# A change to a kernel

A Trainium2 kernel in raw Bass. Each change is traced through the code before it is run; then its result is given, and at the end why.

## The inputs

From the reference program:

~~~python
D_MODEL = 1024
BATCH = 1
SEQ = 1024
DEPTH = 2
CHUNK = 64
N_EVEN = (DEPTH + 1) // 2
N_ODD = DEPTH // 2
RMS_EPS = 1e-6
L2_EPS = 1e-6
F32 = jnp.float32
BRANCH_WIDTH = D_MODEL // 2
MIX_WIDTH = 2 * BRANCH_WIDTH
GDN_HEAD_DIM = 128
GDN_HEADS = BRANCH_WIDTH // GDN_HEAD_DIM
GDN_CONV = 4
SWA_HEAD_DIM = 64
SWA_Q_HEADS = BRANCH_WIDTH // SWA_HEAD_DIM
SWA_KV_HEADS = SWA_Q_HEADS // 4
SWA_KV_WIDTH = SWA_KV_HEADS * SWA_HEAD_DIM
SWA_WINDOW = 128
SWA_WINDOW_CHUNKS = SWA_WINDOW // CHUNK
REL_BUCKETS = 32
REL_MAX_DIST = SWA_WINDOW
S5_GROUP = 16
S5_GROUPS = BRANCH_WIDTH // S5_GROUP
S5_STATE = 64
RWKV_HEAD_DIM = 64
RWKV_HEADS = BRANCH_WIDTH // RWKV_HEAD_DIM
RWKV_DECAY_LORA = 64
RWKV_A_LORA = 64
RWKV_GN_EPS = 64e-5
RWKV_SHIFT_WIDTH = 3 * BRANCH_WIDTH + RWKV_DECAY_LORA + RWKV_A_LORA
EVEN_SIZES = (3 * BRANCH_WIDTH, GDN_HEADS, GDN_HEADS, BRANCH_WIDTH, BRANCH_WIDTH, SWA_KV_WIDTH, SWA_KV_WIDTH, BRANCH_WIDTH)
EVEN_COLS = sum(EVEN_SIZES)
~~~

The reference program's inputs, by name, type and shape:

~~~text
x: float32 [1, 1024, 1024]
even_norm: float32 [1, 1024]
even_w_in: float32 [1, 1024, 3336]
gdn_conv_w: float32 [1, 4, 1536]
gdn_a_log: float32 [1, 4]
gdn_dt_bias: float32 [1, 4]
gdn_out_norm: float32 [1, 128]
swa_q_norm: float32 [1, 64]
swa_k_norm: float32 [1, 64]
swa_sinks: float32 [1, 8]
even_w_out: float32 [1, 1024, 1024]
rel_bias: float32 [32, 8]
odd_norm: float32 [1, 1024]
odd_w_in: float32 [1, 1024, 3200]
s5_lambda_re: float32 [1, 32, 64]
s5_lambda_im: float32 [1, 32, 64]
s5_log_step: float32 [1, 32]
s5_b_re: float32 [1, 32, 64, 16]
s5_b_im: float32 [1, 32, 64, 16]
s5_c_re: float32 [1, 32, 16, 64]
s5_c_im: float32 [1, 32, 16, 64]
s5_d: float32 [1, 512]
s5_w_glu: float32 [1, 512, 1024]
rwkv_mu: float32 [1, 1664]
rwkv_w0: float32 [1, 512]
rwkv_w2: float32 [1, 64, 512]
rwkv_a0: float32 [1, 512]
rwkv_a2: float32 [1, 64, 512]
rwkv_k_k: float32 [1, 512]
rwkv_k_a: float32 [1, 512]
rwkv_r_k: float32 [1, 8, 64]
rwkv_ln_w: float32 [1, 512]
rwkv_ln_b: float32 [1, 512]
odd_w_out: float32 [1, 1024, 1024]
~~~

## The kernel

This version passes the check below. Parts that the changes do not touch are left out, as marked.

~~~python
from contextlib import ExitStack
import math
import numpy as np
import concourse.bass as bass
from concourse import mybir
F32 = mybir.dt.float32
F32R = mybir.dt.float32r
I32 = mybir.dt.int32
ALU = mybir.AluOpType
ACT = mybir.ActivationFunctionType
AX = mybir.AxisListType.X
D, T, P = 1024, 1024, 128
KT = D // P
NT = T // P
W = D // 2
WB = W // P
HG = 4
RMS_EPS, L2_EPS, GN_EPS = 1e-6, 1e-6, 64e-5
EVEN = dict(q=0, k=W, v=2 * W, beta=3 * W, za=3 * W + 2 * HG, qb=4 * W + 2 * HG, kb=5 * W + 2 * HG,
            vb=5 * W + 2 * HG + P, zb=5 * W + 2 * HG + 2 * P)
EVEN_COLS = 6 * W + 2 * HG + 2 * P
ODD = dict(u=0, zc=W, r=2 * W, k=3 * W, v=4 * W, wa=5 * W, zd=5 * W + P)
ODD_COLS = 6 * W + P
NEG = -1.0e30
C_ID, C_ONE, C_ONE2 = 0, 128, 256
C_UT0 = C_M4 = 384
C_HOT = 896
C_START = C_HOT + 192
# ... lines 29 to 35 stand in the diff
    c[:, C_ID:C_ID + P] = j == i
    c[:, C_ONE:C_ONE + P] = 1
# ... lines 38 to 42 left out
    half, exact = 16, 8
# ... lines 44 to 46 left out
    c[bucket, C_HOT + np.arange(191)] = 1
    c[:, C_START:C_START + T] = np.arange(T) % P != 0
    c[:, C_SUM + 31] = 1
    c[:64, C_SUM2 + 31] = 1
# ... lines 51 to 64 stand in the diff
        self.base = -(-nc.sbuf_base // 64) * 64
# ... lines 66 to 85 stand in the diff
        if len(shape) == 2:
            v = v.rearrange("p (a b) -> p a b", b=shape[1])
        return v
    def at(self, col, shape, rows=(0, P)):
        n = int(np.prod(shape))
        (lo, area), = [(lo, area) for lo, hi, area in self.areas if lo <= col and col + n <= hi]
        v = area[rows[0]:rows[1], col - lo:col - lo + n]
        if len(shape) == 1:
            return v
        names = "abcd"[:len(shape)]
        return v.rearrange(f"p ({' '.join(names)}) -> p {' '.join(names)}", **{x: s for x, s in zip(names[1:], shape[1:])})
A_CST = 0
A_MISC = 3200
A_BIG = 4224
A_F = [20608 + 4096 * i for i in range(7)]
A_T = 49280
GDN_INVERT = dict(blocks=A_F[3], lanes=A_F[3] + 1024, inverse=A_F[3] + 2048, corner=A_F[3] + 3072, products=A_F[4])
# ... lines 103 to 106 left out
        self.eng, self.sem, self.n = eng, sem, 0
# ... lines 108 to 111 left out
def bc(ap, n):
    p, a = ap.shape
    return ap.rearrange("p (a o) -> p a o", o=1).to_broadcast([p, a, n])
# ... lines 115 to 118 left out
def norm_transpose(co, tag, src, gain, ahead, constants_in=None):
# ... lines 120 to 123 left out
    tmp = [co.at(A_T + 1024 + 512 * i, (4, P)) for i in range(4)]
# ... lines 125 to 128 left out
    gained, summed, squared, rooted, inverted, scaled, turned, gained_x, high, low_even, low_odd, one_hot = (
# ... lines 130 to 132 left out
    with nc.Block() as block:
# ... lines 134 to 144 left out
        def _(act):
# ... lines 146 to 154 left out
            for i in range(NT):
# ... lines 156 to 158 left out
                nc.scalar.activation(sd[:, i:i + 1], ss[:, i:i + 1], ACT.Sqrt).then_inc(rooted, 1)
                if i:
                    high_part(2 * i - 2)
                    high_part(2 * i - 1)
            high_part(2 * NT - 2)
# ... lines 164 to 170 stand in the diff
                dve.wait_ge(turned, n + 1)
                if n >= 4:
                    dve.wait_ge((low_even, low_odd)[n % 2], n // 2 - 1)
                nc.vector.tensor_tensor(tmp[n % 4], co.ps[:, n % 8, :].rearrange("p (k t) -> p k t", t=P),
                                        bc(gn[:, 4 * (n % 2):4 * (n % 2) + 4], P), ALU.mult).then_inc(gained_x, 1)
            def low_part(n):
                dve.wait_ge(high, n + 1)
                nc.vector.tensor_tensor(part(xl, n), tmp[n % 4], part(xh, n).bitcast(F32), ALU.subtract).then_inc(low_odd, 1)
# ... lines 179 to 197 left out
        def _(pool):
            for n in range(0, 2 * NT, 2):
                pool.wait_ge(high, n + 1)
                nc.gpsimd.tensor_tensor(part(xl, n), tmp[n % 4], part(xh, n).bitcast(F32), ALU.subtract).then_inc(low_even, 1)
# ... lines 202 to 217 left out
def project_ahead(co, tag, w, blocks, small=None):
    co.weights_in = [co.sem(f"{tag}_w{i}") for i in range(3)]
    co.small_in = co.sem(f"{tag}_small_in")
# ... lines 221 to 224 left out
def project(co, tag, w, blocks, conv_w=None, small=None, mu=None, also=None):
# ... lines 226 to 230 left out
    RAW = T + 4
    raw = [co.at(A_T + RAW * i, (RAW,)) for i in range(2)]
    tmp = [co.at(A_F[5] + 7168, (T,)), co.at(A_T + 2 * RAW, (T,))]
# ... lines 234 to 240 left out
    cw_in, cw_half, high, low, small_high, small_low, multiplied, evacuated, convolved, tanhed, finished, small_done, small_taken, small_turned, small_out, pads, dch = (
# ... lines 242 to 245 left out
    for n, (_, kind, _) in enumerate(blocks):
# ... lines 247 to 251 left out
    with nc.Block() as block:
# ... lines 253 to 300 left out
        def _(act):
# ... lines 302 to 317 left out
            for n, (_, kind, dst) in enumerate(blocks):
# ... lines 319 to 325 left out
                nc.scalar.activation(out.rearrange("p (h t) -> p h t", h=2), co.ps[:, 2 * (n % 2):2 * (n % 2) + 2, :], ACT.Copy,
                                     scale=0.5 if kind == "gate" else 1.0).then_inc(evacuated, 1)
# ... lines 328 to 348 left out
        def _(dve):
# ... lines 350 to 357 left out
            for n, (_, kind, dst) in enumerate(blocks):
# ... lines 359 to 365 left out
                if kind == "conv":
# ... lines 367 to 371 left out
                    nc.vector.scalar_tensor_tensor(dst, x[:, 1:1 + T], cw[:, c, 0:1], dst, ALU.mult, ALU.add).then_inc(convolved, 1)
                if n in post_no:
                    dve.wait_ge(tanhed, post_no[n] + 1)
                    y = x[:, 4:4 + T] if kind == "gate" else dst
# ... lines 376 to 389 stand in the diff
    hs = [slice(512 * h, 512 * h + 512) for h in range(2)]
    gates = [n for n, item in enumerate(items) if item[3] is not None]
    with nc.Block() as block:
        if fetch or ahead:
            @block.sync
            def _(sp):
                for dst, src, sem in ahead:
                    sp.dma_start(dst, src).then_inc(sem, 16)
                for dst, src in fetch:
                    sp.dma_start(dst, src).then_inc(fetched, 16)
                if fetch:
                    sp.wait_ge(fetched, 16 * len(fetch))
        @block.scalar
        def _(act):
            for n, item in enumerate(items):
                if n >= 3:
# ... lines 406 to 416 stand in the diff
        def _(pool):
# ... lines 418 to 426 stand in the diff
        def _(pe):
# ... lines 428 to 456 stand in the diff
                    dve.wait_ge(gated, gates.index(n) + 1)
                v = x.rearrange("p (h t) -> p h t", h=2)
                nc.vector.scalar_tensor_tensor(v, v, gain, co.ps[:, 2 + 2 * (n % 3):4 + 2 * (n % 3), :], ALU.mult, ALU.mult).then_inc(normed, 1)
def strided(ap, at, *dims):
    return bass.AP(ap.tensor, ap.offset + at, [list(ap.ap[0])] + [list(d) for d in dims])
def diagonal_blocks(nc, dst, store, first, b):
    rows = slice(32 * b, 32 * b + 32)
    return nc.scalar.activation(dst[rows, first:first + 4, :], store[rows, first:first + 4, 32 * b:32 * b + 32], ACT.Copy)
# ... lines 465 to 480 stand in the diff
        def _(pool):
            nc.gpsimd.memset(v, 0.0).then_inc(cleared, 1)
            pool.wait_ge(cleared, 1)
            nc.gpsimd.memset(strided(v, 0, (B + 1, B)), 1.0).then_inc(cleared, 1)
            pool.wait_ge(x_ready, 1)
            nc.gpsimd.memset(x11[0:32, :, 32:64], 0.0).then_inc(zeroed, 1)
        @block.vector
        def _(dve):
            link = Chain(dve, chain)
            tt, reduce = nc.vector.tensor_tensor, nc.vector.tensor_reduce
            link(nc.vector.transpose(strided(ub, 0, (1, B), (B, B)), strided(dc, 0, (1, B), (B, M))))
            dve.wait_ge(cleared, 2)
            s = H * (B + 1)
            link(nc.vector.tensor_scalar(strided(v, 14 * B + 15, (s, 2), (1, 1)), strided(ub, 14 * B + 15, (s, 2), (1, 1)), -1.0, None, ALU.mult))
            for i in range(13, -1, -1):
                n = 15 - i
# ... lines 497 to 537 stand in the diff
        @block.tensor
        def _(pe):
            mm = lambda out, lhs, rhs: nc.tensor.matmul(out, lhs, rhs, start=True, stop=True)
# ... lines 541 to 552 stand in the diff
                    mm(bank(quarter[0], 4 + h, 32)[:, i, :], ym[quarter[1], m, :], vm[quarter[1], m, :])
                    mm(bank(quarter[2], 6 + h, 32)[:, i, :], ym[quarter[3], m, :], vm[quarter[3], m, :])
                    last = mm(bank(quarter[1], h, 32)[:, i, :], vm[quarter[1], m, :], ym[quarter[1], m, :])
                last.then_inc(z_made, 1)
            pe.wait_ge(x_placed, 2)
            pe.wait_ge(zeroed, 1)
            for g in range(4):
                pe.wait_ge(x10_out, g // 2 + 1)
# ... lines 561 to 572 left out
def gdn_gates(co, a_log, dt_bias):
    nc = co.nc
    m = A_MISC
    N = NT * HG
# ... lines 577 to 582 left out
    loaded, on_act, on_dve, on_pe, dch = (co.sem(f"gate_{x}") for x in ("loaded", "on_act", "on_dve", "on_pe", "dch"))
    with nc.Block() as block:
        @block.sync
        def _(sp):
            sp.dma_start(dtb, dt_bias.rearrange("(o h) -> o h", o=1).to_broadcast([P, HG])).then_inc(loaded, 16)
            sp.dma_start(alog, a_log.rearrange("(o h) -> o h", o=1).to_broadcast([P, HG])).then_inc(loaded, 16)
# ... lines 589 to 622 left out
        def _(pe):
            pe.wait_ge(on_dve, 3)
            nc.tensor.matmul(co.ps[:, 0, 0:N], co.at(A_CST + C_UT0, (P,)), g, start=True, stop=True).then_inc(on_pe, 1)
            nc.tensor.matmul(co.ps[:, 1, 0:N], co.at(A_CST + C_ONE, (P,)), g, start=True, stop=True).then_inc(on_pe, 1)
# ... lines 627 to 636 left out
    bank = lambda b: co.ps[:, b, :].rearrange("p (h t) -> p h t", h=HG)
    gbank = lambda c: bank(2 if c % 2 == 0 else 6)
    blocks = co.at(GDN_INVERT["blocks"], (NT * HG, 32))
    cumulated, products, clipped, decayed, grown, masked, qkd, n_made, q_scaled, turned, k_out, v_out, sliced, dch = (
        co.sem(f"gdn_{x}") for x in ("cumulated", "products", "clipped", "decayed", "grown", "masked", "qkd", "n_made", "q_scaled", "turned", "k_out", "v_out", "sliced", "dch"))
# ... lines 642 to 735 left out
def gdn_state(co):
# ... lines 737 to 740 left out
    S, R, VN = (co.at(A_T + 512 * i, (HG, P)) for i in range(3))
    bank = lambda b, pair: co.ps[:, 2 * b + pair, 0:256].rearrange("p (h t) -> p h t", h=2)
    zeroed, ks, resid, vn_made, vn_out, outs, o_out, updated = (
        co.sem(f"gds_{x}") for x in ("zeroed", "ks", "resid", "vn_made", "vn_out", "outs", "o_out", "updated"))
    with nc.Block() as block:
        @block.gpsimd
        def _(pool):
            nc.gpsimd.memset(S, 0.0).then_inc(zeroed, 1)
# ... lines 749 to 814 left out
    qh, kd, vw, bias, bias0 = swa_views(co)
# ... lines 816 to 818 left out
    hot = co.at(A_CST + C_HOT, (192,), (0, 32))
# ... lines 820 to 844 left out
        def _(pool):
            nc.gpsimd.memset(kd[:, :, 0:64], 0.0).then_inc(padded, 1)
            nc.gpsimd.memset(vbp[:, 0:64], 0.0).then_inc(padded, 1)
        @block.tensor
        def _(pe):
            pe.wait_ge(tabled, 16)
            last = nc.tensor.matmul(co.ps[0:heads, 0, 0:192], rb, hot, start=True, stop=True)
            last.then_inc(hotted, 1)
            pe.wait_ge(padded, 2)
            for n in range(NC):
                last = nc.tensor.transpose(co.ps[:, 2 + n // 4, (n % 4) * P:(n % 4 + 1) * P], vbp[:, 64 * n:64 * n + P], co.at(A_CST + C_ID, (P,)))
            last.then_inc(turned, 1)
        @block.scalar
        def _(act):
            move(act, (2, 3))
            for h in range(2):
                act.dma_start(sink[64 * h:64 * h + 64, :], sinks.rearrange("(o b h) -> h o b", o=1, h=2)[h].to_broadcast([64, WB])).then_inc(moved, 16)
            act.wait_ge(turned, 1)
            nc.scalar.activation(vw.rearrange("p (b n) d -> p b (n d)", b=4), co.ps[:, 2:6, :], ACT.Copy).then_inc(vout, 1)
        @block.vector
        def _(dve):
            dve.wait_ge(hotted, 1)
            nc.vector.tensor_copy(table, co.ps[0:heads, 0, 0:192]).then_inc(tabulated, 1)
            dve.wait_ge(biased, 32)
            nc.vector.memset(bias0[:, :, 0:64], NEG)
            nc.vector.tensor_copy(bias0[:, :, 64:P], bias[:, :, 64:P]).then_inc(out1, 1)
# ... lines 871 to 874 left out
    bias = co.at(A_BIG + 8192 + 2176 + 2048, (WB, P))
    bias0 = co.at(A_BIG + 8192 + 2176 + 2048 + 512, (WB, P))
    return qh, kd, vw, bias, bias0
def swa_attend(co, zb):
    nc = co.nc
    qh, kd, vw, bias, bias0 = swa_views(co)
# ... lines 881 to 887 left out
    scored, maxed, inverted, shifted, powered, normed, turned, pt_out, mixed, gated, dch = (
        co.sem(f"swa_{x}") for x in ("scored", "maxed", "inverted", "shifted", "powered", "normed", "turned", "pt_out", "mixed", "gated", "dch"))
# ... lines 890 to 892 left out
    with nc.Block() as block:
# ... lines 894 to 972 left out
        def _(act):
# ... lines 974 to 978 left out
            for n in range(steps):
# ... lines 980 to 983 left out
                for c in range(C):
                    act.wait_ge(turned, C * n + c + 1)
                    nc.scalar.activation(pt[n % 2][:, WB * c:WB * c + WB, :], banks(4)[:, WB * c:WB * c + WB, :], ACT.Copy).then_inc(pt_out, 1)
def project_out(co, tag, w, mixed, hi_at, lo_at, res, dst, stored, ahead=None):
    nc = co.nc
    mh, ml = ([co.rounded(f"{tag}_{n}{k}", at[k], (T,)) for k in range(KT)] for n, at in (("mh", hi_at), ("ml", lo_at)))
# ... lines 990 to 995 stand in the diff
    with nc.Block() as block:
        @block.sync
        def _(sp):
            for k in range(KT):
# ... lines 1000 to 1014 left out
        def _(act):
            for k in range(KT):
                nc.scalar.activation(mh[k], mixed[k], ACT.Copy).then_inc(high_m, 1)
                act.wait_ge(loaded[k % 3], 16 * (k // 3 + 1))
                nc.scalar.activation(wh[:, k, :], wr[k % 3], ACT.Copy).then_inc(high_w, 1)
        @block.gpsimd
        def _(pool):
# ... lines 1022 to 1027 stand in the diff
                for k in range(KT):
                    if g == 0:
                        pe.wait_ge(low_m, k + 1)
                        pe.wait_ge(low_w, k + 1)
                    for i in range(4):
# ... lines 1033 to 1035 left out
                        for h in range(2):
                            hs = slice(h * 512, (h + 1) * 512)
# ... lines 1038 to 1041 left out
        def _(dve):
            for k in range(KT):
                dve.wait_ge(high_w, k + 1)
                nc.vector.tensor_tensor(wl[:, k, :], wr[k % 3], wh[:, k, :].bitcast(F32), ALU.subtract).then_inc(low_w, 1)
            for t in range(NT):
# ... lines 1047 to 1052 stand in the diff
    co.xt = [co.rounded(f"xt_{n}", A_BIG + 8192 * i, (KT, T)) for i, n in enumerate(("hi", "lo"))]
    co.w_parts = [[co.rounded(f"w_{n}{i}", A_F[5] + 3072 + 2048 * m + 1024 * i, (KT, P)) for i in range(2)] for m, n in enumerate(("hi", "lo"))]
    co.small_parts = [co.rounded(f"wsmall_{n}", A_MISC + 704 + 64 * i, (KT, 8)) for i, n in enumerate(("hi", "lo"))]
    co.row_parts = [co.rounded(f"rows_{n}", A_T + 1024 * i, (T,)) for i, n in enumerate(("hi", "lo"))]
    co.hot_r = co.rounded("one_hot", A_MISC + 832, (32,))
    co.pairs_r = co.rounded("pairs", A_T + 3072, (5, P))
    co.eps_at = {RMS_EPS: A_MISC + 568, GN_EPS: A_MISC + 569, 128 * L2_EPS: A_MISC + 570, 64 * RMS_EPS: A_MISC + 571}
    with nc.Block() as block:
        @block.sync
        def _(sp):
            sp.dma_start(co.at(A_CST, (C_ALL,)), cst).then_inc(co.constants_in, 16)
        @block.gpsimd
        def _(pool):
            for eps, col in co.eps_at.items():
                nc.gpsimd.memset(co.at(col, (1,)), eps).then_inc(set_, 1)
def even_layer(co, a, x, dst):
# ... lines 1069 to 1072 left out
    blocks = [(EVEN["q"] + P * b, "conv", q[b]) for b in range(WB)]
# ... lines 1074 to 1092 left out
    swa_attend(co, co.at(A_F[6], (WB, T)))
    gdn_gates(co, a["gdn_a_log"][0], a["gdn_dt_bias"][0])
# ... lines 1095 to 1105 stand in the diff
TP1 = 6.28125
TP2 = float(np.float32(np.floor((TWO_PI - TP1) * 2 ** 21) / 2 ** 21))
# ... lines 1108 to 1110 left out
    tt = nc.vector.tensor_tensor
# ... lines 1112 to 1117 left out
class S5:
    def __init__(self, co):
        B = A_BIG
# ... lines 1121 to 1136 left out
def s5_ahead(co, a):
    lre, lim, ls = (S5(co).small(i) for i in range(3))
    co.s5_loaded = co.sem("s5_loaded")
    loads = [(lre, a["s5_lambda_re"][0].rearrange("(a g) p -> g p a", g=2)), (lim, a["s5_lambda_im"][0].rearrange("(a g) p -> g p a", g=2))]
    loads += [(ls[64 * g:64 * g + 64, :], a["s5_log_step"][0].rearrange("(o a g) -> g o a", o=1, g=2)[g].to_broadcast([64, NPAIR])) for g in range(2)]
    return [(dst, src, co.s5_loaded) for dst, src in loads]
def s5_tables(co, a, u, u5, fetch):
    nc = co.nc
# ... lines 1145 to 1155 stand in the diff
            for b in range(WB):
                sp.wait_ge(u_turned, b + 1)
                sp.dma_start(u5[b * P:(b + 1) * P, :, :], u2[:, b, :, :]).then_inc(u_stored, 16)
            for dst, src in fetch:
                sp.dma_start(dst, src).then_inc(fetched, 16)
            sp.wait_ge(u_stored, 16 * WB)
            sp.wait_ge(on_dve, 6)
            for j in range(SC8):
                sp.dma_start(s.us[16 * j:16 * j + 16, :, :], u5[:, j, :].rearrange("(g c) n -> c g n", c=SCH)).then_inc(co.s5_u_in, 16)
# ... lines 1165 to 1201 left out
        def _(dve):
# ... lines 1203 to 1234 left out
            tmp = [co.at(A_BIG + 4096, (NPAIR, SCH)), co.at(A_BIG + 4096 + 256, (NPAIR, SCH))]
# ... lines 1236 to 1263 left out
            dve.wait_ge(on_dve, 5)
            nc.vector.memset(t1, 0.0).then_inc(on_dve, 1)
# ... lines 1266 to 1269 left out
                link(nc.vector.tensor_copy(u0, n0))
                link(nc.vector.tensor_copy(u1, n1))
# ... lines 1272 to 1278 stand in the diff
        @block.vector
        def _(dve):
            link = Chain(dve, dch)
# ... lines 1282 to 1290 left out
        def _(pool):
            nc.gpsimd.memset(s.toep, 0.0).then_inc(zeroed, 1)
        @block.tensor
        def _(pe):
            for n in range(4):
                for m in range(4):
                    for g in range(2):
                        a, rows = 4 * n + m, slice(64 * g, 64 * g + 64)
# ... lines 1299 to 1303 left out
        def _(act):
            kst = s.kst.rearrange("p (n m g) t -> p n m g t", n=4, g=2)
            for n in range(4):
                act.wait_ge(made, n + 1)
                for g in range(2):
                    nc.scalar.activation(kst[:, n, :, g, :], co.ps[0:SCH, 2 * n + g, :].rearrange("p (m t) -> p m t", m=4), ACT.Copy).then_inc(taken, 1)
        @block.sync
        def _(sp):
            sp.wait_ge(zeroed, 1)
            sp.wait_ge(taken, 8)
            for j in range(SC8):
                sp.dma_start(s.toep[16 * j:16 * j + 16, :, 16 * j:P], s.kst[:, :, 0:P - 16 * j]).then_inc(placed, 16)
def s5_scan(co, y5):
    nc = co.nc
    s = S5(co)
# ... lines 1319 to 1326 stand in the diff
            for n in range(4):
                for i in range(2):
# ... lines 1329 to 1335 left out
            for n in range(4):
                pe.wait_ge(ready, n + 1)
                for g in range(2):
                    for m in range(4):
                        a, rows = 4 * n + m, slice(64 * g, 64 * g + 64)
# ... lines 1341 to 1371 left out
        def _(act):
            us = s.us.rearrange("p (n m g) t -> p n m g t", n=4, g=2)
            for n in range(4):
                for g in range(2):
                    act.wait_ge(made, 2 * n + g + 1)
                    nc.scalar.activation(us[:, n, :, g, :], co.ps[:, 4 * g + n, :].rearrange("p (m t) -> p m t", m=4), ACT.Copy).then_inc(taken, 1)
        @block.sync
        def _(sp):
            sp.wait_ge(taken, 8)
# ... lines 1381 to 1386 stand in the diff
    u = co.at(A_BIG + 4096, (WB, T))
    wg = co.at(A_BIG + 8192, (WB, 2 * W))
# ... lines 1389 to 1391 left out
    loaded, cubed, tanhed, gelu, made_a, tanh_b, gated, dch = (
        co.sem(f"glu_{x}") for x in ("loaded", "cubed", "tanhed", "gelu", "made", "tanh_b", "gated", "dch"))
    block_loaded, wloaded = ([co.sem(f"glu_{n}{b}") for b in range(WB)] for n in ("loaded", "wloaded"))
    ahead_in = co.sem("glu_ahead")
    with nc.Block() as block:
# ... lines 1397 to 1407 left out
        def _(dve):
# ... lines 1409 to 1414 left out
            for b in range(WB):
                dve.wait_ge(block_loaded[b], 32)
                yb, ub = y[:, b, :], u[:, b, :]
# ... lines 1418 to 1467 left out
        self.scale = co.at(m + 640, (2, NT))
# ... lines 1469 to 1487 left out
        def _(act):
            nc.scalar.activation(x.wa[0:64, :], x.wa[0:64, :], ACT.Tanh).then_inc(done, 1)
        @block.vector
        def _(dve):
            nc.vector.tensor_scalar(x.cols["w0"], x.cols["w0"], 0.5, None, ALU.mult).then_inc(hd, 1)
            nc.vector.tensor_scalar(x.cols["a0"], x.cols["a0"], 0.5, None, ALU.mult).then_inc(hd, 1)
            nc.vector.tensor_scalar(x.cols["omka"], x.cols["k_a"], -1.0, 1.0, ALU.mult, ALU.add).then_inc(hd, 1)
# ... lines 1495 to 1498 left out
    made, tanhed, formed, rk, bonus, bout, dch = (co.sem(f"r7f{half}_{y}") for y in ("made", "tanhed", "formed", "rk", "bonus", "bout", "dch"))
# ... lines 1500 to 1515 left out
        def _(act):
            for j in range(2):
                act.wait_ge(made, j + 1)
                for part, (out, bias) in enumerate(((x.lw[j], "w0"), (x.b[:, j, :], "a0"))):
                    nc.scalar.activation(out, co.ps[:, 4 * j + 2 * part:4 * j + 2 * part + 2, :].rearrange("p h t -> p (h t)"), ACT.Tanh, bias=c_(bias, j), scale=0.5).then_inc(tanhed, 1)
# ... lines 1521 to 1539 left out
    centred, shifted, expd, sc, scd, dch = (co.sem(f"r7d{half}_{y}") for y in ("centred", "shifted", "expd", "sc", "scd", "dch"))
# ... lines 1541 to 1544 left out
        link = Chain(dve, dch)
        tt = nc.vector.tensor_tensor
# ... lines 1547 to 1573 left out
        def _(pool):
            for j in range(2):
                nc.gpsimd.tensor_tensor(x.b[:, j, :], x.b[:, j, :], x.kk[:, j, :], ALU.mult).then_inc(rated, 1)
        @block.vector
        def _(dve):
            tt = nc.vector.tensor_tensor
            for j in range(2):
                tt(x.r[:, j, :], x.r[:, j, :], e[j][0], ALU.mult).then_inc(used, 1)
                tt(x.k[:, j, :], x.k[:, j, :], e[j][1], ALU.mult).then_inc(used, 1)
                dve.wait_ge(rated, j + 1)
                tt(x.b[:, j, :], x.b[:, j, :], e[j][1], ALU.mult).then_inc(used, 1)
                tt(x.kk[:, j, :], x.kk[:, j, :], e[j][2], ALU.mult).then_inc(used, 1)
def r7_pairs(co, half):
    nc = co.nc
    x = R7(co, half)
    store = co.at(A_BIG, (NT * 4, 4, P))
    mask = co.at(A_CST + C_M4, (4, P)).bitcast(I32)
    blocks, n_st = co.at(R7_INVERT["blocks"], (NT * 4, 32)), store_slot(co, 1)
    zeroed, made, kept, sliced = (co.sem(f"r7p{half}_{y}") for y in ("zeroed", "made", "kept", "sliced"))
    with nc.Block() as block:
        @block.gpsimd
        def _(pool):
            for i in range(4):
                nc.gpsimd.memset(store[:, 8 * i + 4:8 * i + 8, :, :], 0.0).then_inc(zeroed, 1)
        @block.tensor
        def _(pe):
            for c in range(NT):
                ct = slice(c * P, (c + 1) * P)
                for h in range(4):
                    n = 4 * c + h
                    j, rows = h // 2, slice(64 * (h % 2), 64 * (h % 2) + 64)
# ... lines 1605 to 1611 left out
        def _(act):
            for c in range(NT):
                act.wait_ge(kept, 4 * c + 4)
                for b in range(4):
                    diagonal_blocks(nc, blocks, n_st, 4 * c, b).then_inc(sliced, 1)
        @block.vector
        def _(dve):
# ... lines 1619 to 1622 left out
            for n in range(4 * NT):
                dve.wait_ge(made, n + 1)
                nc.vector.copy_predicated(store[:, n, :, :], mask, co.ps[:, n % 8, :].rearrange("p (s t) -> p s t", s=4)).then_inc(kept, 1)
def r7_state(co, half, gates):
    nc = co.nc
    x = R7(co, half)
    store = co.at(A_BIG, (NT * 4, 4, P))
    ident = co.at(A_CST + C_ID, (P,))
    tok = [[co.at(A_T + 384 * (2 * j + i), (3, P)) for i in range(2)] for j in range(2)]
# ... lines 1632 to 1637 stand in the diff
    gates_in = co.sem(f"r7s{half}_gates_in")
    with nc.Block() as block:
        @block.sync
        def _(sp):
            for j in range(2):
                sp.dma_start(x.zd[:, j, :], gates[WB + x.b0 + j]).then_inc(gates_in, 16)
            sp.wait_ge(gates_in, 32)
        @block.gpsimd
# ... lines 1646 to 1651 stand in the diff
            def turn(c):
# ... lines 1653 to 1713 left out
        def _(act):
# ... lines 1715 to 1721 left out
            for c in range(NT):
                if c + 1 < NT:
                    take(c + 1)
                for j in range(2):
# ... lines 1726 to 1729 left out
                    nc.scalar.activation(SA[j], bank(2, j), ACT.Copy, scale=-1.0).then_inc(sa_out, 1)
# ... lines 1731 to 1736 stand in the diff
    y = x.kk.rearrange("p j (g v) -> p (j g) v", v=64)
    sq = co.at(A_BIG, (32, 64))
# ... lines 1739 to 1741 left out
    summed, rooted, normed, turned, mapped, done, dch = (co.sem(f"r7n{half}_{y_}") for y_ in ("summed", "rooted", "normed", "turned", "mapped", "done", "dch"))
# ... lines 1743 to 1747 left out
            def _(sp):
                for dst, src in ahead:
                    sp.dma_start(dst, src).then_inc(loaded, 16)
                sp.wait_ge(loaded, 16 * len(ahead))
# ... lines 1752 to 1767 left out
        def _(act):
            act.wait_ge(summed, 1)
            nc.scalar.activation(rs, var, ACT.Sqrt, bias=co.at(co.eps_at[GN_EPS], (1,)), scale=1.0 / 64).then_inc(rooted, 1)
            for j in range(2):
                act.wait_ge(turned, j + 1)
                nc.scalar.activation(yt[j], co.ps[:, 2 * j:2 * j + 2, :].rearrange("p h t -> p (h t)"), ACT.Identity, bias=c_("ln_b", j), scale=c_("ln_w", j)).then_inc(mapped, 1)
        @block.tensor
        def _(pe):
            pe.wait_ge(normed, 1)
            for j in range(2):
                for c in range(NT):
                    last = nc.tensor.transpose(co.ps[:, 2 * j + c // 4, (c % 4) * P:(c % 4 + 1) * P], x.kk[:, j, c * P:(c + 1) * P], ident)
                last.then_inc(turned, 1)
def odd_layer(co, a, x, dst):
# ... lines 1782 to 1785 left out
    blocks = [(ODD["u"] + P * b, "plain", u[b]) for b in range(WB)]
# ... lines 1787 to 1793 left out
    s5_tables(co, a, co.at(A_F[0], (WB, T)), u5, fetch=[(zc[b], zg[b]) for b in range(WB)])
# ... lines 1795 to 1798 left out
    for half in range(2):
# ... lines 1800 to 1804 left out
        r7_pairs(co, half)
# ... lines 1806 to 1813 stand in the diff
          "swa_sinks", "even_w_out", "rel_bias", "odd_norm", "odd_w_in", "s5_lambda_re", "s5_lambda_im", "s5_log_step",
          "s5_b_re", "s5_b_im", "s5_c_re", "s5_c_im", "s5_d", "s5_w_glu", "rwkv_mu", "rwkv_w0", "rwkv_w2", "rwkv_a0",
          "rwkv_a2", "rwkv_k_k", "rwkv_k_a", "rwkv_r_k", "rwkv_ln_w", "rwkv_ln_b", "odd_w_out"]
def build(nc, a, cst, out):
    with ExitStack() as ctx:
        co = Core(nc, ctx)
# ... lines 1820 to 1826 stand in the diff
    from concourse.bass_utils import run_bass_kernel_spmd
    nc = bacc.Bacc("TRN2", target_bir_lowering=False, num_devices=1)
    arrays = {f"in_{n}": np.ascontiguousarray(inputs[n]) for n in INPUTS}
# ... lines 1830 to 1836 left out
~~~

## The check

Each version is built for the chip and then run in the instruction-level simulator with its race detector on. The run must end, and the outputs must be finite and agree with the reference within bounds. A version can fail by a data race, a semaphore race, a deadlock, NaN or inf, wrong values, a read of memory that it has not written, or a refusal by the build. The simulator fills memory that was never written with NaN and refuses most reads of bytes that still belong to an earlier tile.

## Change 1, to the kernel above

~~~diff
--- before.py
+++ after.py
@@ -29,7 +29,10 @@
 C_SUM = C_START + 1024
 C_SUM2 = C_SUM + 63
 C_PARAM = C_SUM2 + 63
-C_ALL = C_PARAM + 6
+C_ROW = C_PARAM + 6
+C_QUARTER = C_ROW + 32
+C_LATE = C_QUARTER + 4
+C_ALL = C_LATE + 1
 def constants():
     c = np.zeros((P, C_ALL), np.float32)
     j, i = np.arange(P)[:, None], np.arange(P)[None, :]
@@ -51,14 +54,17 @@
     c[64:, C_SUM2 + 32] = 1
     c[:, C_PARAM], c[:, C_PARAM + 1] = 1, 1
     for at, n, scale, eps in ((0, 8, 1, 64 * RMS_EPS), (8, 2, 1 / 64, RMS_EPS), (10, 4, 128, 128 * L2_EPS), (14, 4, 1, L2_EPS)):
-        c[at:at + n, C_PARAM], c[at:at + n, C_PARAM + 1] = scale, eps
+        for q in range(4):
+            c[32 * q + at:32 * q + at + n, C_PARAM], c[32 * q + at:32 * q + at + n, C_PARAM + 1] = scale, eps
     c[:, C_PARAM + 2], c[:, C_PARAM + 3] = 1 / 128, RMS_EPS
     c[:, C_PARAM + 4], c[:, C_PARAM + 5] = 1, L2_EPS
+    c[:, C_ROW:C_ROW + 32] = j % 32 == np.arange(32)
+    c[:, C_QUARTER:C_QUARTER + 4] = j // 32 == np.arange(4)
+    c[:, C_LATE] = -1.0 * (np.arange(P) % 32 >= 16)
     return c
 class Core:
     def __init__(self, nc, ctx):
         self.nc, self.ctx = nc, ctx
-        self.n_sem = 0
         self.taken = []
         self.output_stored = [nc.alloc_semaphore(name=f"output_stored{i}") for i in range(3)]
         ctx.enter_context(nc.allow_non_contiguous_dma(reason="per-channel vectors"))
@@ -66,20 +72,20 @@
         self.areas = [(lo, hi, nc.alloc_sbuf_tensor_at(name, [P, hi - lo], F32, offset=self.base + 4 * lo))
                       for name, lo, hi in AREAS]
         self.ps = ctx.enter_context(nc.psum_tensor("banks", [P, 8, 512], F32))
-    def sem(self, name):
+    def sem(self, name, kept=False):
         handle = self.nc.alloc_semaphore(name=name)
-        self.n_sem += 1
-        self.taken.append(handle)
+        if not kept:
+            self.taken.append(handle)
         return handle
-    def end_part(self):
-        with self.nc.Block() as block:
-            @block.gpsimd
-            def _(pool):
-                for handle in self.taken:
-                    pool.sem_clear(handle)
-        for handle in self.taken:
+    def old_sems(self):
+        old, self.taken = self.taken, []
+        return old
+    def clear(self, pool, old):
+        for handle in old:
+            pool.sem_clear(handle)
+    def release(self, old):
+        for handle in old:
             self.nc.release_semaphore(handle)
-        self.taken = []
     def rounded(self, name, col, shape):
         t = self.nc.alloc_sbuf_tensor_at(name, [P, int(np.prod(shape))], F32R, offset=self.base + 4 * col)
         v = t[:, :]
@@ -164,7 +170,7 @@
             high_part(2 * NT - 1)
             if constants_in is not None:
                 act.wait_ge(constants_in, 16)
-                nc.scalar.activation(co.hot_r, co.at(A_CST + C_ID, (32,)), ACT.Copy).then_inc(one_hot, 1)
+                nc.scalar.activation(co.hot_r, co.at(A_CST + C_ROW, (32,)), ACT.Copy).then_inc(one_hot, 1)
         @block.vector
         def _(dve):
             def gained_part(n):
@@ -376,14 +382,15 @@
                     nc.vector.scalar_tensor_tensor(y, tmp[post_no[n] % 2], 1.0, y, ALU.add, ALU.mult).then_inc(finished, 1)
 def norm_blocks(co, tag, items, params, fetch=(), ahead=(), beside=None):
     nc = co.nc
-    R = 32
+    R, Q = 32, T // 4
     sq = [co.at(A_T + 1024 * i, (T,)) for i in range(3)]
-    rows = co.at(A_T + 2048, (T,), (0, R))
-    high, low = (x[0:R, :] for x in co.row_parts)
-    scale, eps = (co.at(A_CST + C_PARAM + 2 * params + i, (1,), (0, R)) for i in range(2))
+    rows = co.at(A_T + 2048, (Q,))
+    high, low = co.row_parts
+    scale, eps = (co.at(A_CST + C_PARAM + 2 * params + i, (1,)) for i in range(2))
     first_row = np.cumsum([0] + [P // item[1] for item in items]).tolist()
-    hot = co.hot_r[0:R, :]
-    pairs = co.pairs_r[0:R, :, :]
+    hot, pairs = co.hot_r, co.pairs_r
+    own_quarter = co.at(A_CST + C_QUARTER, (4,))
+    quarters = [(slice(R * q, R * q + R), slice(Q * q, Q * q + Q)) for q in range(4)]
     N = len(items)
     paired, squared, summed, rooted, inverted, high_r, low_r, spread, normed, gated, fetched = (co.sem(f"{tag}_{x}") for x in (
         "paired", "squared", "summed", "rooted", "inverted", "high_r", "low_r", "spread", "normed", "gated", "fetched"))
@@ -406,11 +413,10 @@
                     act.wait_ge(summed, n - 2)
                 nc.scalar.activation(sq[n % 3], item[0], ACT.Square).then_inc(squared, 1)
             act.wait_ge(summed, N)
-            for h in range(2):
-                nc.scalar.activation(rows[:, hs[h]], co.ps[0:R, h, :], ACT.Sqrt, bias=eps, scale=scale).then_inc(rooted, 1)
-            for h in range(2):
-                act.wait_ge(inverted, h + 1)
-                nc.scalar.activation(high[:, hs[h]], rows[:, hs[h]], ACT.Copy).then_inc(high_r, 1)
+            nc.scalar.activation(rows, co.ps[:, 0, 0:Q], ACT.Sqrt, bias=eps, scale=scale).then_inc(rooted, 1)
+            act.wait_ge(inverted, 1)
+            for q, (_, of) in enumerate(quarters):
+                nc.scalar.activation(high[:, of], rows, ACT.Copy, scale=own_quarter[:, q:q + 1]).then_inc(high_r, 1)
             if beside:
                 beside["scalar"](act)
         @block.gpsimd
@@ -418,9 +424,6 @@
             for n in gates:
                 pool.wait_ge(squared, n + 1)
                 nc.gpsimd.tensor_tensor(items[n][0], items[n][0], items[n][3], ALU.mult).then_inc(gated, 1)
-            for h in range(2):
-                pool.wait_ge(high_r, h + 1)
-                nc.gpsimd.tensor_tensor(low[:, hs[h]], rows[:, hs[h]], high[:, hs[h]].bitcast(F32), ALU.subtract).then_inc(low_r, 1)
             if beside:
                 beside["gpsimd"](pool)
         @block.tensor
@@ -428,29 +431,32 @@
             for n, item in enumerate(items):
                 pe.wait_ge(squared, n + 1)
                 at = (C_SUM if item[1] == 128 else C_SUM2) + R - 1 - first_row[n]
-                for h in range(2):
-                    last = nc.tensor.matmul(co.ps[0:R, h, :], co.at(A_CST + at, (R,)), sq[n % 3][:, hs[h]], start=n == 0, stop=n == N - 1)
+                for own, of in quarters:
+                    last = nc.tensor.matmul(co.ps[own, 0, 0:Q], co.at(A_CST + at, (R,)), sq[n % 3][:, of], start=n == 0, stop=n == N - 1)
                 last.then_inc(summed, 1)
             pe.wait_ge(paired, 1)
-            pe.wait_ge(low_r, 2)
+            pe.wait_ge(low_r, 4)
             for n, item in enumerate(items):
                 if n >= 3:
                     pe.wait_ge(normed, n - 2)
+                r = first_row[n]
                 for h in range(2):
                     out = co.ps[:, 2 + 2 * (n % 3) + h, :]
-                    r = first_row[n]
-                    spreader = pairs[:, r // 2, :] if item[1] == 64 else hot[:, r:r + 1].to_broadcast([R, P])
+                    spreader = pairs[:, r // 2, :] if item[1] == 64 else hot[:, r:r + 1].to_broadcast([P, P])
                     nc.tensor.matmul(out, spreader, low[:, hs[h]], start=True, stop=False)
                     last = nc.tensor.matmul(out, spreader, high[:, hs[h]], start=False, stop=True)
                 last.then_inc(spread, 1)
         @block.vector
         def _(dve):
-            nc.vector.tensor_copy(co.pairs_r[0:R, :, :].rearrange("p i (m c) -> p (i m) c", c=64), bc(co.at(A_CST + C_ID, (10,), (0, R)), 64)).then_inc(paired, 1)
+            nc.vector.tensor_copy(pairs.rearrange("p i (m c) -> p (i m) c", c=64), bc(co.at(A_CST + C_ROW, (10,)), 64)).then_inc(paired, 1)
             if beside:
                 beside["vector"](dve)
-            for h in range(2):
-                dve.wait_ge(rooted, h + 1)
-                nc.vector.reciprocal(rows[:, hs[h]], rows[:, hs[h]]).then_inc(inverted, 1)
+            dve.wait_ge(rooted, 1)
+            nc.vector.reciprocal(rows, rows).then_inc(inverted, 1)
+            dve.wait_ge(inverted, 1)
+            for q, (_, of) in enumerate(quarters):
+                dve.wait_ge(high_r, q + 1)
+                nc.vector.scalar_tensor_tensor(low[:, of], rows, own_quarter[:, q:q + 1], high[:, of].bitcast(F32), ALU.mult, ALU.subtract).then_inc(low_r, 1)
             for n, (x, group, gain, gate) in enumerate(items):
                 dve.wait_ge(spread, n + 1)
                 if gate is not None:
@@ -465,16 +471,19 @@
 def invert(co, tag, store, at):
     nc = co.nc
     M, B, H = 32, 32, 16
-    dc, ub, v, tmp, w = (co.at(at[n], (size,)) for n, size in (("blocks", M * B), ("lanes", B * B), ("inverse", B * B), ("products", 3072), ("corner", H * H)))
+    dc, ub, v, tmp = (co.at(at[n], (size,)) for n, size in (("blocks", M * B), ("lanes", B * B), ("inverse", B * B), ("products", 512)))
     vm, xm = co.at(at["blocks"], (M, B)), co.at(at["lanes"], (M, B))
     x11, y64 = (co.at(at["products"], (M, 64), (64 * i, 64 * i + 64)) for i in range(2))
     ym = co.at(at["products"] + 2048, (M, B))
+    coupled = co.at(at["inverse"], (M, B))
+    late = co.at(A_CST + C_LATE, (1,))
     quarter = [slice(32 * b, 32 * b + 32) for b in range(4)]
     half = [slice(0, 64), slice(64, 128)]
     bank = lambda rows, i, s: co.ps[rows, i, :].rearrange("p (m s) -> p m s", s=s)
     free_first = (0, 2, 1, 3)
-    cleared, chain, x_ready, v_ready, zeroed, x_placed, v_placed, y_made, y_out, z_made, x10_out, z_out, yy_made, yy_out, zz_made, zz_out = (
-        co.sem(f"{tag}_{x}") for x in ("cleared", "chain", "x_ready", "v_ready", "zeroed", "x_placed", "v_placed", "y_made", "y_out", "z_made",
+    ms = [slice(H * h, H * h + H) for h in range(2)]
+    cleared, chain, x_ready, v_ready, c_made, c_out, cx_made, cv_made, x_full, v_full, zeroed, x_placed, v_placed, y_made, y_out, z_made, x10_out, z_out, yy_made, yy_out, zz_made, zz_out = (
+        co.sem(f"{tag}_{x}") for x in ("cleared", "chain", "x_ready", "v_ready", "c_made", "c_out", "cx_made", "cv_made", "x_full", "v_full", "zeroed", "x_placed", "v_placed", "y_made", "y_out", "z_made",
                                        "x10_out", "z_out", "yy_made", "yy_out", "zz_made", "zz_out"))
     with nc.Block() as block:
         @block.gpsimd
@@ -497,41 +506,39 @@
                 prod = strided(tmp, 0, (n * n, 2), (n, n), (1, n))
                 link(tt(prod, strided(ub, i * B + i + 1, (s, 2), (0, n), (1, n)), strided(v, (i + 1) * (B + 1), (s, 2), (1, n), (B, n)), ALU.mult))
                 link(reduce(strided(v, i * B + i + 1, (s, 2), (1, n)), prod, AX, ALU.add, negate=True))
-            for c, n in ((0, 8), (8, 16)):
-                prod = strided(tmp, 1024 * (c // 8), (8 * n, H), (n, 8), (1, n))
-                link(tt(prod, strided(ub, H, (B, H), (0, 8), (1, n)), strided(v, s + c, (0, H), (1, 8), (B, n)), ALU.mult))
-                link(reduce(strided(w, c, (H, H), (1, 8)), prod, AX, ALU.add))
-            for j, k, n in ((0, 0, 16), (8, 8, 8)):
-                prod = strided(tmp, 2048 * (j // 8), (H * n, 8), (n, H), (1, n))
-                link(tt(prod, strided(v, j * B + k, (B, 8), (0, H), (1, n)), strided(w, k * H, (0, 8), (1, H), (H, n)), ALU.mult))
-                link(reduce(strided(v, j * B + H, (B, 8), (1, H)), prod, AX, ALU.add, negate=True))
             nc.vector.transpose(strided(xm, 0, (1, B), (B, M)), strided(v, 0, (B, B), (1, B))).then_inc(x_ready, 1)
             nc.vector.transpose(strided(vm, 0, (1, B), (B, M)), strided(v, 0, (1, B), (B, B))).then_inc(v_ready, 1)
-            dve.wait_ge(v_ready, 1)
+            for h in range(2):
+                dve.wait_ge(cx_made, h + 1)
+                nc.vector.tensor_tensor(xm[:, ms[h], 0:H], xm[:, ms[h], 0:H], bank(slice(0, P), 4 + h, H)[:, 0:H, :], ALU.add).then_inc(x_full, 1)
+                dve.wait_ge(cv_made, h + 1)
+                nc.vector.tensor_tensor(vm[:, ms[h], H:B], vm[:, ms[h], H:B], bank(slice(0, P), 6 + h, H)[:, 0:H, :], ALU.add).then_inc(v_full, 1)
+            dve.wait_ge(v_full, 2)
             for b in (2, 3, 0, 1):
                 nc.vector.tensor_copy(store[quarter[b], :, 32 * b:32 * b + 32], vm[quarter[b], :, :]).then_inc(v_placed, 1)
             for h in range(2):
-                ms = slice(H * h, H * h + H)
                 dve.wait_ge(z_made, h + 1)
-                nc.vector.tensor_copy(store[quarter[2], ms, 96:128], bank(quarter[2], 6 + h, 32)).then_inc(z_out, 1)
-                nc.vector.tensor_copy(store[quarter[0], ms, 32:64], bank(quarter[0], 4 + h, 32)).then_inc(z_out, 1)
+                nc.vector.tensor_copy(store[quarter[2], ms[h], 96:128], bank(quarter[2], 6 + h, 32)).then_inc(z_out, 1)
+                nc.vector.tensor_copy(store[quarter[0], ms[h], 32:64], bank(quarter[0], 4 + h, 32)).then_inc(z_out, 1)
             for g in range(4):
                 dve.wait_ge(zz_made, g + 1)
                 nc.vector.tensor_copy(store[half[0], 8 * g:8 * g + 8, 64:128], bank(half[0], 4 + free_first[g], 64)).then_inc(zz_out, 1)
         @block.scalar
         def _(act):
             copy = lambda to, of, scale=1.0: nc.scalar.activation(to, of, ACT.Copy, scale=scale)
-            act.wait_ge(x_ready, 1)
+            for h in range(2):
+                act.wait_ge(c_made, h + 1)
+                nc.scalar.activation(coupled[:, ms[h], :], bank(slice(0, P), h, B), ACT.Copy, scale=late).then_inc(c_out, 1)
+            act.wait_ge(x_full, 2)
             copy(x11[0:32, :, 0:32], xm[quarter[0], :, :]).then_inc(x_placed, 1)
             copy(x11[32:64, :, 32:64], xm[quarter[1], :, :]).then_inc(x_placed, 1)
             for h in range(2):
-                ms = slice(H * h, H * h + H)
                 act.wait_ge(y_made, h + 1)
-                copy(ym[quarter[1], ms, :], bank(quarter[1], h, 32), -1.0).then_inc(y_out, 1)
-                copy(ym[quarter[3], ms, :], bank(quarter[3], 2 + h, 32), -1.0).then_inc(y_out, 1)
+                copy(ym[quarter[1], ms[h], :], bank(quarter[1], h, 32), -1.0).then_inc(y_out, 1)
+                copy(ym[quarter[3], ms[h], :], bank(quarter[3], 2 + h, 32), -1.0).then_inc(y_out, 1)
             for h in range(2):
                 act.wait_ge(z_made, h + 1)
-                copy(x11[32:64, H * h:H * h + H, 0:32], bank(quarter[1], h, 32)).then_inc(x10_out, 1)
+                copy(x11[32:64, ms[h], 0:32], bank(quarter[1], h, 32)).then_inc(x10_out, 1)
             for g in range(4):
                 act.wait_ge(yy_made, g + 1)
                 copy(y64[:, 8 * g:8 * g + 8, :], bank(half[1], free_first[g], 64), -1.0).then_inc(yy_out, 1)
@@ -541,12 +548,30 @@
             pe.wait_ge(x_ready, 1)
             for h in range(2):
                 for i in range(H):
+                    for b, own in enumerate(quarter):
+                        top = slice(32 * b, 32 * b + H)
+                        last = mm(bank(own, h, B)[:, i, :], store[top, H * h + i, 32 * b:32 * b + 32], xm[top, H * h + i, :])
+                last.then_inc(c_made, 1)
+            pe.wait_ge(v_ready, 1)
+            for h in range(2):
+                pe.wait_ge(c_out, h + 1)
+                for i in range(H):
+                    for own in quarter:
+                        last = mm(bank(own, 4 + h, H)[:, i, :], vm[own, H * h + i, :], coupled[own, H * h + i, 0:H])
+                last.then_inc(cx_made, 1)
+                for i in range(H):
+                    for own in quarter:
+                        last = mm(bank(own, 6 + h, H)[:, i, :], coupled[own, H * h + i, :], vm[own, H * h + i, H:B])
+                last.then_inc(cv_made, 1)
+            for h in range(2):
+                pe.wait_ge(x_full, h + 1)
+                for i in range(H):
                     m = H * h + i
                     mm(bank(quarter[1], h, 32)[:, i, :], store[quarter[0], m, 32:64], xm[quarter[0], m, :])
                     last = mm(bank(quarter[3], 2 + h, 32)[:, i, :], store[quarter[2], m, 96:128], xm[quarter[2], m, :])
                 last.then_inc(y_made, 1)
-            pe.wait_ge(v_ready, 1)
             for h in range(2):
+                pe.wait_ge(v_full, h + 1)
                 pe.wait_ge(y_out, 2 * h + 2)
                 for i in range(H):
                     m = H * h + i
@@ -990,6 +1015,7 @@
     wh, wl = co.xt
     wr = [co.at(A_F[4] + 1024 * i, (D,)) for i in range(3)]
     rr = [co.at(A_T + 1024 * i, (D,)) for i in range(3)]
+    old = co.old_sems()
     loaded = ahead or [co.sem(f"{tag}_w{i}") for i in range(3)]
     resin = [co.sem(f"{tag}_r{i}") for i in range(3)]
     high_w, high_m, low_w, low_m, multiplied, added = (co.sem(f"{tag}_{x}") for x in ("high_w", "high_m", "low_w", "low_m", "multiplied", "added"))
@@ -1022,6 +1048,7 @@
             for k in range(KT):
                 pool.wait_ge(high_m, k + 1)
                 nc.gpsimd.tensor_tensor(ml[k], mixed[k], mh[k].bitcast(F32), ALU.subtract).then_inc(low_m, 1)
+            co.clear(pool, old)
         @block.tensor
         def _(pe):
             for g in range(NT // 4):
@@ -1047,6 +1074,7 @@
                 dve.wait_ge(multiplied, t + 1)
                 dve.wait_ge(resin[t % 3], 16 * (t // 3 + 1))
                 nc.vector.tensor_tensor(rr[t % 3], rr[t % 3], co.ps[:, 2 * (t % 4):2 * (t % 4) + 2, :].rearrange("p b n -> p (b n)"), ALU.add).then_inc(added, 1)
+    co.release(old)
 def start(co, cst):
     nc = co.nc
     co.constants_in, set_ = co.sem("constants"), co.sem("epsilons")
@@ -1095,11 +1123,11 @@
     gdn_chunks(co)
     invert(co, "gi", store_slot(co, 0), GDN_INVERT)
     gdn_state(co)
-    w_in = [co.sem(f"eout_w{k}") for k in range(3)]
+    w_in = [co.sem(f"eout_w{k}", kept=True) for k in range(3)]
     norm_blocks(co, "eo", [(x_, 128, on, za_) for x_, za_ in zip(v, za)], 1,
                 ahead=[(co.at(A_F[4] + 1024 * k, (D,)), a["even_w_out"][0][k * P:(k + 1) * P, :], sem) for k, sem in enumerate(w_in)])
     project_out(co, "eout", a["even_w_out"][0], v + zb,
-                [A_F[0] + 1024 * k for k in range(KT)], [A_F[2] + 1024 * k for k in range(KT)], x, dst, [co.sem(f"eout_stored{i}") for i in range(3)], ahead=w_in)
+                [A_F[0] + 1024 * k for k in range(KT)], [A_F[2] + 1024 * k for k in range(KT)], x, dst, [co.sem(f"eout_stored{i}", kept=True) for i in range(3)], ahead=w_in)
 SG, SP, SCH, SC8 = 32, 64, 16, 8
 NPAIR = SG // 2
 TWO_PI = 2 * math.pi
@@ -1145,11 +1173,11 @@
     s = S5(co)
     (lre, lim, ls, dt, ar, ai, mag, mag8, sn, cs, lbre, lbim, den, fre, fim, k_, r_, t1, t2, u0, u1, n0, n1) = (s.small(i) for i in range(23))
     loaded = co.s5_loaded
-    b_in, c_in, on_act, on_dve, on_pe, taken, dch, uin, fetched = (co.sem(f"s5t_{x}") for x in ("b_in", "c_in", "on_act", "on_dve", "on_pe", "taken", "dch", "uin", "fetched"))
+    b_in, c_in, on_act, on_dve, on_pe, taken, dch, fetched = (co.sem(f"s5t_{x}") for x in ("b_in", "c_in", "on_act", "on_dve", "on_pe", "taken", "dch", "fetched"))
     u2 = co.at(A_BIG + 8192, (WB, SC8, P))
     u_turned, u_stored = co.sem("s5u_turned"), co.sem("s5u_stored")
     ident = co.at(A_CST + C_ID, (P,))
-    co.s5_u_in = uin
+    co.s5_u_in = co.sem("s5t_uin", kept=True)
     with nc.Block() as block:
         @block.sync
         def _(sp):
@@ -1272,7 +1300,8 @@
 def s5_toeplitz(co):
     nc = co.nc
     s = S5(co)
-    made, taken, zeroed, placed, dch = (co.sem(f"s5k_{x}") for x in ("made", "taken", "zeroed", "placed", "dch"))
+    made, taken, zeroed, dch = (co.sem(f"s5k_{x}") for x in ("made", "taken", "zeroed", "dch"))
+    placed = co.sem("s5k_placed", kept=True)
     u0, u1, n0, n1, t1, t2 = (s.small(i) for i in (19, 20, 21, 22, 17, 18))
     co.s5_placed = placed
     with nc.Block() as block:
@@ -1319,8 +1348,12 @@
     mag8 = s.small(7)
     decay_all = co.at(A_F[0], (4, 4, P))
     tmp = [co.at(A_F[0] + 2048 + 512 * i, (4 * P,)) for i in range(2)]
+    old = co.old_sems()
     fed, ready, made, taken, stored, dch = (co.sem(f"s5s_{x}") for x in ("fed", "ready", "made", "taken", "stored", "dch"))
     with nc.Block() as block:
+        @block.gpsimd
+        def _(pool):
+            co.clear(pool, old)
         @block.tensor
         def _(pe):
             pe.wait_ge(co.s5_u_in, 16 * SC8)
@@ -1381,6 +1414,7 @@
             for j in range(SC8):
                 sp.dma_start(y5[:, j, :].rearrange("(g c) n -> c g n", c=SCH), s.us[16 * j:16 * j + 16, :, :]).then_inc(stored, 16)
             sp.wait_ge(stored, 16 * SC8)
+    co.release(old)
 def s5_glu(co, d_skip, w_glu, u5, y5, zc, ahead):
     nc = co.nc
     y = co.at(A_BIG, (WB, T))
@@ -1632,6 +1666,7 @@
     S = [co.at(A_T + 1536 + P * j, (P,)) for j in range(2)]
     R = [co.at(A_T + 1792 + P * j, (P,)) for j in range(2)]
     SA = [co.at(A_T + 2048 + P * j, (P,)) for j in range(2)]
+    old = co.old_sems()
     zeroed, turned, tok_out, rs, r_out, solved, sa_out, ys, y_out, grown, added, updated = (
         co.sem(f"r7s{half}_{y}") for y in ("zeroed", "turned", "tok_out", "rs", "r_out", "solved", "sa_out", "ys", "y_out", "grown", "added", "updated"))
     bank = lambda b, j: co.ps[:, 2 * b + j, 0:P]
@@ -1646,6 +1681,7 @@
         def _(pool):
             for j in range(2):
                 nc.gpsimd.memset(S[j], 0.0).then_inc(zeroed, 1)
+            co.clear(pool, old)
         @block.tensor
         def _(pe):
             pe.wait_ge(zeroed, 2)
@@ -1731,6 +1767,7 @@
                 for j in range(2):
                     act.wait_ge(ys, 2 * c + j + 1)
                     nc.scalar.activation(x.kk[:, j, c * P:(c + 1) * P], bank(3, j), ACT.Copy).then_inc(y_out, 1)
+    co.release(old)
 def r7_finish(co, half, ahead=()):
     nc = co.nc
     x = R7(co, half)
@@ -1806,8 +1843,6 @@
         invert(co, f"ri{half}", store_slot(co, 1), R7_INVERT)
         r7_state(co, half, zg)
         r7_finish(co, half, rates if half == 0 else ())
-        if half == 0:
-            co.end_part()
     project_out(co, "oout", a["odd_w_out"][0], zc + r,
                 [A_F[2] + 1024 * k for k in range(KT)], [A_F[0] + 1024 * k for k in range(4)] + [A_F[6] + 1024 * k for k in range(4)], x, dst, co.output_stored)
 INPUTS = ["x", "even_norm", "even_w_in", "gdn_conv_w", "gdn_a_log", "gdn_dt_bias", "gdn_out_norm", "swa_q_norm", "swa_k_norm",
@@ -1820,7 +1855,6 @@
         h = nc.dram_tensor("h_between_layers", (T, D), F32, kind="Internal").ap()
         start(co, cst)
         even_layer(co, a, a["x"][0], h)
-        co.end_part()
         odd_layer(co, a, h, out[0])
 def kernel(**inputs):
     import concourse.bacc as bacc
~~~

### Trace

1. The diff, hunk by hunk.
- Constants: adds C_ROW (32 columns), C_QUARTER (4), C_LATE (1). PARAM rows are repeated in four quadrants.
- Core: `end_part` becomes `old_sems`/`clear`/`release`, and `kept=True` keeps a semaphore off the list.
- norm_transpose: `hot_r` is filled from C_ROW.
- norm_blocks: the sums go to four quadrants of bank 0, columns 0:256. `rows` is [128, 256], and high/low are [128, 1024].
- invert: DVE products for the 16x16 coupling are replaced by PE matmuls, with new semaphores c_made, c_out, cx_made, cv_made, x_full, v_full and a new view `coupled` at `at["inverse"]`.
- project_out, s5_scan, r7_state: Pool clears old semaphores. The even layer and S5 mark several semaphores kept. The `end_part` calls go.

2. Constants. C_START = 1088, C_SUM = 2112, C_SUM2 = 2175, C_PARAM = 2238, C_ROW = 2244, C_QUARTER = 2276, C_LATE = 2280, C_ALL = 2281. A_MISC is 3200, so the table fits below it. The highest PARAM row is 32*3 + 14 + 4 = 114, inside 128.

3. norm_blocks, sums. For each item, four matmuls write `co.ps[own, 0, 0:Q]` with `start=n == 0`. Does one quarter's start clear another's bits? The Trainium skill's PSUM page gives the cleared zone as the bank times the quadrants written, and each `own` is one quadrant. All four contract 128 partitions, so only column tiles differ. All of bank 0's columns 0:256 are written before Sqrt reads them after `summed` reaches N.

4. norm_blocks, spread. `rows` shares A_T+2048 with sq[2], and the row parts share A_T and A_T+1024 with sq[0] and sq[1]; all are rewritten only after `summed` N. Reciprocal increments `inverted`, which Act and DVE both wait for. For q = 0, high[:, 0:256] = rows times a mask that is 1 on partitions 0..31. For q = 3, columns 768:1024 keep partitions 96..127. Low q waits `high_r` q+1, and PE waits `low_r` 4. Each of the 128 rows is written, zeros included, so no NaN enters the 128-row contraction. `hot` is 1 at 32q + r for every q, and exactly one quarter is non-zero per column. The spread value is right.

5. invert, algebra. The transposes give xm[j, m, i] = V[i, j] and vm[i, m, j] = V[i, j]. c is (V[:, 0:16] N[0:16, :])^T. The factor `late` leaves -(V00 U01)^T in rows 16..31 and zero above. cx gives V01^T into xm[..., 0:16], and cv gives V01 into vm[..., 16:32]. Both agree with -V00 U01 V11, which the removed DVE code computed.

6. invert, products space. `products` shrinks to 512. The last trip i = 0 has n = 15 and needs 2*225 = 450 elements. It fits.

7. invert, PSUM. c writes bank h, four quadrants, from four row tiles. The PSUM page reports collisions between row tiles in one bank x quadrant; here each row tile b writes its own quadrant b. The vendor sentence quoted there is stricter and names the whole bank, so this remains a smaller doubt. Bank reuse: Y in bank h waits x_full, which follows c_out through PE and cx_made; Z in banks 4+h and 6+h waits v_full, issued by DVE after both of its reads.

8. invert, the memory of `coupled`. `v` is `co.at(at["inverse"], (B*B,))` and `coupled` is `co.at(at["inverse"], (M, B))`: the same 1024 columns, A_F[3]+2048 onward in the GDN call. Who last reads v? The two transposes on DVE:
`nc.vector.transpose(strided(xm, ...), strided(v, ...)).then_inc(x_ready, 1)`
`nc.vector.transpose(strided(vm, ...), strided(v, ...)).then_inc(v_ready, 1)`
The second is the one to order before the first write of `coupled`.

9. Following that write. Act's block begins `act.wait_ge(c_made, h + 1)` and then writes `coupled[:, ms[h], :]`. c_made for h = 0 is incremented by PE after 16*4 = 64 matmuls, and for h = 1 after 64 more. Before them PE has waited only `pe.wait_ge(x_ready, 1)`. `pe.wait_ge(v_ready, 1)` stands after the c loop, so it orders nothing before c_made. Could x_ready imply v_ready? x_ready is 1 when the first transpose completes; the second is later on DVE and may still be reading v. Could Act carry another wait? The hunk replaces its old `act.wait_ge(x_ready, 1)`, and only the lambda precedes the loop. The write to m 0..15 covers columns 0..511 of v, which the vm transpose reads. With x_ready = 1, v_ready = 0, c_made = 1, Act may write while DVE reads. Nothing orders the pair; only the length of 64 matmuls separates them in time.

10. Other invert orders. vm half h is changed by DVE after cv_made h+1, when PE has finished reading it; xm half h after cx_made, when all c reads are finished, since TensorE matmuls complete in order. The store's diagonal blocks are overwritten only after v_full 2, long after c reads them. x11's zeroing waits x_ready, after the last product read. These close.

11. Semaphore clearing. `old = co.old_sems()` precedes the new allocations in each of the three parts, so none of a part's own semaphores is cleared. w_in, eout_stored, s5_u_in and placed, which live across parts, are kept. Waits on the rest belong to earlier Blocks. The total of live semaphores cannot be formed from the printed lines.

12. Weighing. The norm rewrite and the coupling algebra hold up. The four row tiles in one bank are a lesser doubt. The unordered pair of step 9, the vm transpose reading v against Act writing `coupled` over it, arises in every call of invert and first in the GDN call. The race detector should be expected to report it as a data race, even though simulated timing may leave the values intact.

Verdict before the run: it fails with a data race (chance of passing: 9 in 100).

### Result

The version failed with a data race.

~~~text
RaceCondition: Single-core race (core 0)
WRITE(features_51) without proper synchronization with prior op READ(features_51) which is DVE instruction #317, but this WRITE is only synchronized with DVE instructions through #316.
Prior Instruction I-3745 : DVE StreamTranspose out=[dt.float32@features_51_set+12288:[[28672, 128], [1, 32], [32, 32]]] in=[dt.float32@features_51_set+14336:[[28672, 128], [1, 32], [32, 32]]]  update:S[gi_v_ready]++1
Current Instruction I-3776 : ACT Activation wait:S[gi_c_made]>=1 out=[dt.float32@features_51_set+14336:[[28672, 128], [1, 512]]] in=[dt.float32@banks_set:[[4096, 128], [1, 512]], 0, dt.float32@constants_49_set+2280:[[4224, 128], [1, 1]], 0] func=ActivationFunctionType.Copy  update:S[gi_c_out]++1
~~~

## Trying a fix

Step 9 found this fault. DVE #317, updating `gi_v_ready`, is the `vm` transpose reading `v` at features 14336; the Act copy waits `gi_c_made>=1` and covers DVE only through #316. Act needs `v_ready` before its first `coupled` write; waiting there leaves PE's order alone.

~~~diff
--- before.py
+++ after.py
@@ -527,4 +527,5 @@
         def _(act):
             copy = lambda to, of, scale=1.0: nc.scalar.activation(to, of, ACT.Copy, scale=scale)
+            act.wait_ge(v_ready, 1)
             for h in range(2):
                 act.wait_ge(c_made, h + 1)
~~~

`v_ready` is raised once, on completion of the last read of `v`, so both halves of `coupled` are then written after it. DVE raises it without waiting for Act, so no cycle arises, and no semaphore is added. The remaining risk is a second fault hidden behind this early stop: the number of live semaphores in the longer layers, an unprinted overlap in `R7_INVERT`, or the four row tiles in one bank. Passing is more likely than not. Chance of passing: 73 in 100.

The patched version passed the check.

The pass confirms that one Act wait orders the write to `coupled` after the last read of `v`. It cures the fault and adds only the order needed; the patched version was not run on a chip. Act's first copy gives up its overlap with the `vm` transpose, while PE's c matmuls keep theirs. Moving PE's `v_ready` wait above the c loop would also order the pair, but would hold those matmuls back. The printed lines show no second place to mend.

## Why change 1 failed

The deciding rule is the message's: a write must be synchronised with the prior read of the same bytes, and an earlier instruction's semaphore on the same engine does not show that a later one has finished. Before the change, no printed line of `invert` wrote other data over `v` after its transposes, so their last read needed no order before a later write inside `invert`. The new view `coupled` brought that need.

On a chip the engines run independently and synchronise only through semaphores (the Trainium skill, architecture page), so the order is unguaranteed. The 64 matmuls do not order the transpose before the write; neither version was run on a chip, so whether wrong values would show there is not known.

The trace in hindsight. Steps 8 and 9 decided it: they named the buffer, the second transpose, and ACT's write, all as in the message; the state `x_ready` 1, `v_ready` 0 is not printed there but fits it. The counts hold: 16*4 = 64 matmuls before the first `c_made`, m 0..15 as 512 columns, C_ALL = 2281 and 2*225 = 450.

Step 2 has one slip: 32*3 + 14 + 4 = 114 is the exclusive end of the slice, so the highest PARAM row is 113; it still lies inside 128 and nothing rests on it.

Step 7's doubt, four row tiles in different quadrants of one bank, stands in the patched version too, since the repair leaves those matmuls alone; the pass settles it for the checker only. The `cx` and `cv` matmuls, which step 7 does not count among them, also write four quadrants of one bank from four row tiles. The semaphore total in step 11 could not be formed from printed lines; the patched version built with the same allocations.

To carry over. When a new view reuses the columns of an older buffer, find that buffer's last reader and check that the path to the first new write waits for that reader's completion, through its own semaphore or one raised only after it has finished. The semaphore of an earlier instruction on the same engine does not show this.
